# A change to a kernel

A Trainium2 kernel in raw Bass. Each change is traced through the code before it is run; then its result is given, and at the end why.

## The inputs

From the reference program:

~~~python
D_MODEL = 1024
BATCH = 1
SEQ = 512
DEPTH = 1
HEAD_DIM = 64
D_ATTN = D_MODEL // 2
D_RWKV = D_MODEL - D_ATTN
D_MIX = D_ATTN + D_RWKV
N_ATTN_HEADS = D_ATTN // HEAD_DIM
N_RWKV_HEADS = D_RWKV // HEAD_DIM
DILATED_BRANCHES = ((128, 1), (512, 4), (2048, 16))
Q_BLOCK = 128
LORA_DECAY = 32
LORA_AAA = 32
LORA_MV = 32
LORA_GATE = 96
D_FF = 4 * D_MODEL
NORM_EPS = 1e-6
GN_EPS = 64e-5
N_SHIFT = 3 * D_RWKV + LORA_DECAY + LORA_AAA + LORA_GATE
N_COLS_FIRST = 3 * D_ATTN + N_SHIFT
N_COLS_REST = N_COLS_FIRST + LORA_MV
N_ATTN_HEADS_2 = 8
ATTN_WIDTH = N_ATTN_HEADS_2 * HEAD_DIM
POOL_WIDTH = D_MODEL - ATTN_WIDTH
POOL_WINDOWS = (2, 4, 8, 16)
N_POOL_GROUPS = len(POOL_WINDOWS)
POOL_GROUP = POOL_WIDTH // N_POOL_GROUPS
IN_WIDTH = 3 * ATTN_WIDTH + POOL_WIDTH
MOBA_BLOCK = 256
MOBA_TOPK = 3
QUERY_CHUNK = 32
D_FF_2 = 4 * D_MODEL
EPS = 1e-6
_drawn_inputs = setup_inputs
def setup_inputs(seed=0):
    out = dict(first_inputs(seed))
    for name, value in second_inputs(seed + 1).items():
        if name != "x":
            out[name + "_2"] = value
    return out
def setup_inputs(seed=0):
    import zlib
    import numpy as np
    out = dict(_drawn_inputs(seed))
    spreads = {}
    factors = {'decay_up': 4.921,
     'aaa_a0': 3.62,
     'gn_w': 3.133,
     'gn_b': 8.0,
     'norm_mix_2': 7.107,
     'pool_scale_2': 21.851,
     'norm_mlp_2': 19.055,
     'norm_final_2': 7.401}
    for name, (base, spread) in spreads.items():
        noise = np.random.default_rng([zlib.crc32(name.encode()), seed]).standard_normal(out[name].shape)
        drawn = base * np.exp(spread * noise) if base else spread * noise
        out[name] = __import__('jax').numpy.asarray(drawn.astype(out[name].dtype))
    for name, factor in factors.items():
        out[name] = (out[name] * factor).astype(out[name].dtype)
    return out
~~~

## The kernel

This version passes the check below. Parts that the changes do not touch are left out, as marked.

~~~python
from contextlib import ExitStack
import numpy as np
import concourse.bass as bass
from concourse import mybir
F32 = mybir.dt.float32
F32R = mybir.dt.float32r
I32 = mybir.dt.int32
ALU = mybir.AluOpType
ACT = mybir.ActivationFunctionType
AX = mybir.AxisListType.X
P = 128
S = 512
TT = S // P
D = 1024
KT = D // P
H = 8
# ... lines 17 to 23 left out
NB = S // P
# ... lines 25 to 44 left out
def program(nc, a, out):
    with ExitStack() as ctx:
# ... lines 47 to 54 left out
        with ExitStack() as s:
# ... lines 56 to 58 left out
            PT1 = r("PT1", [P, 2, S])
# ... lines 60 to 62 left out
            osq1 = r("osq1", [P, H])
            r("w_hi_rest", [P, 2 * KT * GW - 2 * S - 10 * H])
            On1 = r("On1", [P, TT, 512])
# ... lines 66 to 78 left out
        eps = sb("eps", [P, 3])
# ... lines 80 to 150 left out
        with ExitStack() as s:
            r = held(s)
            r("below_attention", [P, 2 * HP * S + TT * 512])
            bias = r("bias", [P, H, S])
            m_hi = r("m_hi", [P, HP, S], F32R)
            m_lo = r("m_lo", [P, HP, S], F32R)
            upad = r("upad", [P, 2, 16 + S])
            uT = r("uT", [P, HP, S])
            wpool = r("wpool", [P, 4, P])
            rcnt = r("rcnt", [P, 4, 16])
            early = r("early", [P, 16])
            negmax2 = r("negmax2", [P, 4 * H])
            rowsum2 = r("rowsum2", [P, 4 * H])
            rinv2 = r("rinv2", [P, 4 * H])
        with ExitStack() as s:
            r = held(s)
            r("below_y", [P, HP * S])
            y_hi = r("y_hi", [P, HP, S], F32R)
            y_lo = r("y_lo", [P, HP, S], F32R)
        xs = xn[:, :, :].rearrange("q t (b s) -> q (t b) s", s=S)
        bonus, gT = xs[:, 0:HP, :], xs[:, HP:2 * HP, :]
        gpost = hsq[:, :, :].rearrange("q a s -> q (a s)")
        gpre = tmp[:, 2:4, :].rearrange("q a s -> q (a s)")
        hn = (tmp[:, 0:2, :].rearrange("q a s -> q (a s)"), hn_odd[:, :])
        yw = yT[:, :, :].rearrange("q (t b) s -> q t (b s)", t=TT)
        block_hi = w_hi[:, :, :, :].rearrange("q s k n -> q (s k n)")
        block_lo = w_lo[:, :, :, :].rearrange("q s k n -> q (s k n)")
        S1, S2, S4 = by_rows(hn_odd[:, 0:S]), by_rows(hn_odd[:, S:2 * S]), by_rows(rstd[:, :])
        Z2 = tmp[:, :, :].rearrange("q (a e) s -> q a e s", e=2)
        PT2 = hsq
        scratch, junk0 = krkv[:, 8:12, :], krkv[:, 12:14, :].rearrange("q a s -> q (a s)")
        eE, eD = xwa[:, :], xag[:, :]
        eI, lx, nrm = (lora_up[:, n, :] for n in range(3))
        WU = tmp[:, 0:2, :].rearrange("q a (h n) -> q (a h) n", n=2 * N)
        Mt = tmp[:, 2:4, :].rearrange("q s (h n) -> q s h n", n=CH)
        Tm, Qm = (hsq[:, n, :].rearrange("q (h n) -> q h n", n=CH) for n in range(2))
        yc = rstd[:, :].rearrange("q (h n) -> q h n", n=N)
        ps = ctx.enter_context(nc.psum_tensor("ps", [P, 8, S], F32))
        kap, rkv = krkv[:, 0:HP, :], krkv[:, HP:4 * HP, :]
        rk, vy = rkv[:, 0:2 * HP, :], rkv[:, 2 * HP:3 * HP, :]
        kr = krkv[:, 0:2 * HP, :].rearrange("q (a p) t -> q p a t", a=2)
        names = (
            "consts_built", "page_loaded", "page_turned", "par_ready", "lora_loaded", "wpool_loaded",
            "gain_loaded", "part_squared", "pre_ready", "sd_ready", "x_rows_ready", "hn_ready", "rows_turned", "slot_free",
            "yg_ready", "hhi_ready",
            "hlo_ready", "w_hi_ready", "w_lo_ready", "mm_done", "tile_evacuated", "shifted", "squared", "square_f32",
            "lora_act", "lora_mm", "lora_evacuated", "kk_sq", "kk_ss", "kk_norm",
            "cum_ready", "lx_ready", "decays_ready", "kk_ready", "prep_pool",
            "bonus_in", "bonus_sum", "prep_done", "gates_folded", "scaled", "la_done", "la_masked", "ka_done", "ka_masked",
            "v_turned", "v_ready", "kap_turned", "kap_ready", "kt_turned", "kt_ready", "bt_turned", "bt_ready",
            "gv_done", "gv_ready", "r0_ready", "t_ready", "m_ready", "q_done", "q0_ready", "q1_ready", "dt_done",
# ... lines 202 to 208 stand in the diff
        sm = {n: sem(n) for n in names}
        w_in = [sem("w_in_even"), sem("w_in_odd")]
        x_in = [sem(f"x_in{c}") for c in range(TT)]
        blk = ctx.enter_context(nc.Block())
        def at(value, i=None, per=0):
            return value if i is None else i * per + value
        def cols(name, i=0, n=1):
            base = PAGE[name][0]
            if isinstance(i, int):
                return par[:, base + i:base + i + n]
            return par[:, bass.ds(i + base, n)]
        def block(t, i):
            return t.rearrange("p h (b t) -> p h b t", t=P)[:, :, i, :]
        def four(x, n=4):
            return x.unsqueeze(1).broadcast_to([P, n, P])
        G_LORA, G_RKV, G_QK1, G_V1, G_OUT1, G_FFN1 = 0, 1, 7, 11, 13, 17
        T_LORA, T_RKV, T_QK1, T_V1, T_OUT1, T_FFN1 = 0, 2, 14, 22, 26, 34
        G_U2, G_IN2, G_OUT2, G_FFN2 = 49, 51, 57, 61
        T_U2, T_IN2, T_OUT2, T_FFN2 = 98, 102, 114, 122
        IN2 = (("qk", 0), ("v", 0), ("qk", 1), ("v", 1), ("qk", 2), ("qk", 3))
        PAIR_AT = (0, 8, 24, 32)
        RKV = (4, 0, 8, 6, 2, 10)
        PREP_IN = (G_RKV + 3, G_RKV + 5, G_QK1 + 1, G_QK1 + 3)
        N_MIX1, N_FFN1, N_MIX2, N_FFN2 = range(4)
        S_MIX1, S_FFN1, S_MIX2, S_FFN2, S_FINAL = 0, 4, 12, 20, 24
        Q_FFN1, Q_MIX2, Q_FFN2, Q_FINAL = 0, 12, 24, 32
        H_MIX1, H_OUT1, H_FFN1, H_MIX2, H_OUT2, H_FFN2 = (8 * n for n in range(6))
        A11, A12, SUM2, SUM1, SUM3, SUM4, A22 = range(7)
        def seven(q):
            return range(4 if q else 0)
        def seventh(b, q, u):
            return 12 * b + 4 * (q - 1) + u
        def group(b, q, u):
            return (G_FFN1, G_FFN2)[b] + 8 * q + u
        def tile_at(b, q, u):
            return (T_FFN1, T_FFN2)[b] + 16 * q + 2 * u
        def square_at(b, q, u):
            return 32 * b + 8 * q + 2 * u
        def done(g):
            return 2 * g + 5 * sum(group(b, q, u) < g for b in range(2) for q in range(4) for u in seven(q))
        def block_free(b, q, u, n):
            g = group(b, q, u)
            if u == 0:
                return done(g - 1 if n < SUM3 else g)
            return done(g - 1) + (0 if n == A22 else n + 1)
        def blocks(w, u, n, count=1):
            at_ = (n + (u % 2 if n == A22 else 0) + 4) % 8 * S
# ... lines 256 to 286 left out
        def _(sp):
# ... lines 288 to 340 left out
            sp.wait_ge(sm["o_turned"], HP)
# ... lines 342 to 384 left out
        def _(pe):
# ... lines 386 to 732 left out
                for pair in (crossed_first[0:2], crossed_first[2:4]):
                    for p in range(HP):
                        for c, e in pair:
                            m = mm(ps[half[c], b + e, p * N:(p + 1) * N], LA[i % 2][half[c], e, p, 1, :], WU[half[c], e * HP + p, N:2 * N],
                                   start=False, stop=False, skip_group_check=True)
                m.then_inc(sm["y_local"], 1)
                pe.wait_ge(sm["y_local"], i + 1)
                for p in range(HP):
                    for e, c in ((0, 0), (1, 1), (0, 1), (1, 0)):
                        m = mm(ps[half[c], b + e, p * N:(p + 1) * N], Yt[half[e], p, c, :], Sc[half[e], (2 * i + c) % 3, p, :],
                               start=False, stop=p == HP - 1, skip_group_check=True)
                m.then_inc(sm["y_done"], 1)
            def turn_output(i, b):
                pe.wait_ge(sm["yn_ready"], i + 1)
                for p in range(HP):
                    m = nc.tensor.transpose(ps[:, b, p * P:(p + 1) * P], yc[:, 2 * p:2 * p + 2, :].rearrange("q e n -> q (e n)"),
                                            ident[:, :])
                m.then_inc(sm["yn_turned"], 1)
            def scores(n):
                p, t = n // TT, n % TT
                after("max_ready", 2 * n)
                for e in range(2):
                    mm(ps[:, 4 + e, 0:(t + 1) * P], qkT[half[e], p, t * P:(t + 1) * P], qkT[half[e], HP + p, 0:(t + 1) * P],
                       start=True, stop=True).then_inc(sm["s_done"], 1)
            def turn_weights(m):
                n, e = m // 2, m % 2
                pe.wait_ge(sm["p_ready"], m + 1)
                after("pt_ready", m)
                for j in range(n % TT + 1):
                    k = nc.tensor.transpose(ps[:, 6, j * P:(j + 1) * P], Z1[:, n % 2, e, j * P:(j + 1) * P], ident[:, :])
                k.then_inc(sm["p_turned"], 1)
            def values(m):
                p, t, e = m // 8, m // 2 % TT, m % 2
                if m % 8 == 0:
                    after("o1_ready", p)
                pe.wait_ge(sm["pt_ready"], m + 1)
                for j in range(t + 1):
                    k = mm(ps[:, 7, e * 256 + t * N:e * 256 + (t + 1) * N], PT1[:, m % 2, j * P:(j + 1) * P],
                           Vn[:, j, p * P + e * N:p * P + (e + 1) * N], start=j == 0, stop=j == t)
                k.then_inc(sm["pv_done"], 1)
            def turn_mix(c):
                pe.wait_ge(sm["o_scaled"], TT)
                after("mix_f32", c - 1)
                for t in range(TT):
                    k = nc.tensor.transpose(ps[:, 4 + c % 2, t * P:(t + 1) * P], On1[:, t, c * P:(c + 1) * P], ident[:, :])
                k.then_inc(sm["o_turned"], 1)
            def attend(m):
                if m < 4 * H:
# ... lines 781 to 789 stand in the diff
                pe.wait_ge(sm["mix_f32"], HP)
                pe.wait_ge(sm["o1_ready"], HP)
                pe.wait_ge(sm["hlo_ready"], H_OUT1 + HP)
                for q in range(2):
                    row_product(ps[:, 4 + u, q * GW:(q + 1) * GW], rows(2 * b + q), g, 0, h_hi, h_lo, True, False,
                                own=q == 0, ks=range(HP))
            def out_second(u):
                g, b = G_OUT1 + u // 2, u % 2
                for q in range(2):
                    c = 2 * b + q
                    for k in range(HP, KT):
                        pe.wait_ge(sm["hlo_ready"], H_OUT1 + HP + (1, 1, 2, 3 + (k - HP) // 2)[c])
                        m = row_product(ps[:, 4 + u, q * GW:(q + 1) * GW], rows(c), g, -HP, y_hi, y_lo, False, k == KT - 1,
                                        ks=range(k, k + 1))
                m.then_inc(sm["mm_done"], 1)
            def beside(i, n):
                if n == 0:
                    key_values(i)
                if n == 1 and i:
                    pe.wait_ge(sm["gv_ready"], i + 1)
                    solve(i - 1, 2)
                if n == 2 and i:
                    carry(i - 1, 2)
                if n == 3 and i:
                    receive(i - 1, 2)
                if n == 4 and i:
                    grow(i - 1, 2)
                    advance(i - 1, 0, 2)
                if n == 5 and i:
                    advance(i - 1, 1, 2)
                    if i > 1:
                        turn_output(i - 2, 2)
                if n == 6 and i:
                    after("y_scaled", i - 1)
                    outputs(i - 1, 2)
                if n == 7 and i + 1 < NB:
                    after("yc_ready", i)
                    pe.wait_ge(sm["gv_ready"], i + 1)
                    gram(i + 1, bh, "la_done")
                if n == 8 and i + 1 < NB:
                    pe.wait_ge(sm["la_masked"], 2 * i + 4)
                    gram(i + 1, rk[:, HP:2 * HP, :], "ka_done")
# ... lines 832 to 839 stand in the diff
            scores(0)
            gram(0, bh, "la_done")
            pe.wait_ge(sm["la_masked"], 2)
            gram(0, rk[:, HP:2 * HP, :], "ka_done")
            pe.wait_ge(sm["ka_masked"], 2)
            turn_values(0)
            for i in range(NB):
                for l in range(nl):
                    m = 2 * (nl * i + l)
                    double(i, l)
                    if m // 2 + 1 < 2 * H:
                        scores(m // 2 + 1)
                    beside(i, 2 * l)
                    attend(m)
                    update(i, l)
                    beside(i, 2 * l + 1)
                    attend(m + 1)
                if i + 1 < NB:
                    pe.wait_ge(sm["v_ready"], i + 2)
                    pe.wait_ge(sm["kap_ready"], i + 2)
                else:
                    pe.wait_ge(sm["yc_ready"], i)
                turn_keys(i)
# ... lines 863 to 868 stand in the diff
            receive(NB - 1, 2)
            grow(NB - 1, 0)
            advance(NB - 1, 0, 0)
            advance(NB - 1, 1, 0)
            outputs(NB - 1, 2)
            out_first(2)
            pe.wait_ge(sm["y_scaled"], NB - 1)
            out_first(3)
            turn_output(NB - 1, 0)
            def scores2(m):
                p, t = m // 8, m // 2 % TT
                pe.wait_ge(sm["max_ready"], 4 * H + m)
                if m == 0:
                    pe.wait_ge(sm["hlo_ready"], H_OUT2 + HP)
                if t == 0:
                    pe.wait_ge(sm["tile_evacuated"], T_IN2 + 2 * IN2.index(("qk", p)) + 2)
                for e in range(2):
                    mm(ps[:, 4 + e, 0:(t + 1) * P], qkT[half[e], p, t * P:(t + 1) * P], qkT[half[e], HP + p, 0:(t + 1) * P],
                       start=True, stop=True).then_inc(sm["s_done"], 1)
            def turn_weights2(m):
                n, e = m // 2, m % 2
                pe.wait_ge(sm["p_scaled"], m + 1)
                pe.wait_ge(sm["pt_ready"], 4 * H + m)
                for j in range(n % TT + 1):
                    k = nc.tensor.transpose(ps[:, 6, j * P:(j + 1) * P], Z2[:, n % 2, e, j * P:(j + 1) * P], ident[:, :])
                k.then_inc(sm["p_turned"], 1)
            def values2(n):
                p, t = n // TT, n % TT
                if t == 0:
                    pe.wait_ge(sm["tile_evacuated"], T_IN2 + 2 * IN2.index(("v", p // 2)) + 2)
                    if 0 < p < 3:
                        pe.wait_ge(sm["mix_f32"], HP + p)
                    if p == 3:
                        pe.wait_ge(sm["hlo_ready"], H_OUT2 + HP + p)
                pe.wait_ge(sm["pt_ready"], 4 * H + 2 * n + 2)
                for j in range(t + 1):
                    for e in range(2):
                        k = mm(ps[half[e], 7, t * P:(t + 1) * P], Vn[:, j, p * P + e * N:p * P + (e + 1) * N],
                               PT2[:, e, j * P:(j + 1) * P], start=j == 0, stop=j == t)
                k.then_inc(sm["pv_done"], 1)
            def tick(n):
                m = half_step(n)
                if m is not None and m % 2 == 0:
                    scores2(m)
                m = half_step(n - 2)
                if m is not None:
                    turn_weights2(m)
# ... lines 916 to 918 left out
            def pooled(g):
                pe.wait_ge(sm["window_ready"], g + 1)
                if g >= 2:
                    pe.wait_ge(sm["hlo_ready"], H_OUT2 + g - 1)
                mm(ps[:, 6 + g % 2, :], wpool[:, g, :], uT[:, g, :], start=True, stop=True).then_inc(sm["pooled"], 1)
# ... lines 924 to 962 left out
            def in_and_attention():
                channels(0, None)
                pe.wait_ge(sm["wpool_loaded"], 16)
                pooled(0)
                pooled(1)
                tokens(1, None)
                pooled(2)
                pooled(3)
# ... lines 971 to 1002 left out
        def _(act):
            af = nc.scalar.activation
            def split(g, i=None, per=0, n=GW):
# ... lines 1006 to 1008 left out
                af(w_hi[:, g % 2, :, 0:n], w_raw[:, g % 2, :, 0:n], ACT.Copy).then_inc(sm["w_hi_ready"], 1)
            def evacuate(g, j, tile, dst, i=None, per=0, func=ACT.Copy, scale=1.0, bank=None):
                act.wait_ge(sm["mm_done"], at(done(g) + j + 1, i, 2 * per))
                af(dst, ps[:, tile % 4 if bank is None else bank, :], func, scale=scale).then_inc(sm["tile_evacuated"], 1)
            def part(src, c, g):
                act.drain()
                af(hn[c % 2][:, 0:src.shape[-1]], src, ACT.Square, accum_out=ssq[:, c, g:g + 1]).then_inc(sm["part_squared"], 1)
            def root(c):
# ... lines 1017 to 1020 left out
                af(sd[:, c:c + 1], ssq[:, c, 3:4], ACT.Sqrt, bias=pre[:, c:c + 1], scale=1.0 / D).then_inc(sm["sd_ready"], 1)
            def second_root(n, c):
                act.wait_ge(sm["x_rows_ready"], 4 * (n - 1) + c + 1)
                af(hn[c % 2], xn[:, c, :], ACT.Square, accum_out=ssq[:, c, 0:1])
                act.drain()
                af(sd[:, TT + c:TT + c + 1], ssq[:, c, 0:1], ACT.Sqrt, bias=eps[:, 0:1], scale=1.0 / D).then_inc(sm["sd_ready"], 1)
            def upper(n, c):
                for b in range(2):
                    act.wait_ge(sm["rows_turned"], 8 * n + 2 * c + b + 1)
                    af(h_hi[:, 4 * b:4 * b + 4, rows(c)], by_k(ps[:, 4 + 2 * (c % 2) + b, :]), ACT.Copy).then_inc(sm["hhi_ready"], 1)
            roots = [0]
            def split_half(g, j):
                columns = slice(j * P, (j + 1) * P)
                af(w_hi[:, g % 2, :, columns], w_raw[:, g % 2, :, columns], ACT.Copy)\
# ... lines 1035 to 1063 left out
            def block_upper(b, q, u, n, src, count=1):
                act.wait_ge(sm["mm_done"], block_free(b, q, u, n + count - 1))
                return af(blocks(block_hi, u, n, count), src, ACT.Copy)
# ... lines 1067 to 1078 left out
            def copied(b, q, u, step):
# ... lines 1080 to 1082 left out
                af(half_slot(b, q, u, j, n), region(b, q, u, 0), ACT.Copy).then_inc(sm["u_ready"], 1)
# ... lines 1084 to 1093 left out
            def square_high(u, j):
                act.drain()
                af(a_hi[:, 2 * u + j, :], tmp[:, 2 * (u % 2) + j, :], ACT.Square).then_inc(sm["a_ready"], 1)
# ... lines 1097 to 1099 left out
            def upper_t(b, n):
# ... lines 1101 to 1105 left out
                af(th[:, (1, 0, 2, 3)[n]], src, ACT.Copy).then_inc(sm["t_hi"], 1)
            def down_upper(g, half):
# ... lines 1108 to 1110 left out
                m = af(w_hi[:, g % 2, k, :], w_raw[:, g % 2, k, :], ACT.Copy)
# ... lines 1112 to 1149 left out
            def ffn(b):
# ... lines 1151 to 1163 left out
                for q in range(4):
# ... lines 1165 to 1174 left out
                    for c in range(4 if q < 3 else 2):
# ... lines 1176 to 1181 left out
                        for j in range(2):
# ... lines 1183 to 1186 left out
                            elif q == 0 and b == 0:
                                act.wait_ge(sm["mm_done"], done(g + c) + j + 1)
                                af(yw[:, 2 * j:2 * j + 2, cols_of(c)], two(ps[:, (tile + 2 * c + j) % 4, :]), ACT.Copy)\
                                    .then_inc(sm["tile_evacuated"], 1)
                return tile + 4
            def first_root(c):
                act.wait_ge(x_in[c], 16)
                af(junk0, xn[:, c, :], ACT.Square, accum_out=ssq[:, c, 0:1])
                act.drain()
                af(sd[:, c:c + 1], ssq[:, c, 0:1], ACT.Sqrt, bias=eps[:, 0:1], scale=1.0 / D).then_inc(sm["sd_ready"], 1)
# ... lines 1197 to 1208 left out
            af(par[:, 0:PAGE_ROWS], ps[:, 3, 0:PAGE_ROWS], ACT.Copy).then_inc(sm["par_ready"], 1)
            for j in range(2):
                act.wait_ge(sm["mm_done"], j + 1)
                act.wait_ge(sm["consts_built"], 2)
                af(zraw[:, j, 1:S + 1], ps[:, j, :], ACT.Copy).then_inc(sm["tile_evacuated"], 1)
# ... lines 1214 to 1216 left out
            def lora(p):
                act.wait_ge(sm["lora_mm"], p + 1)
                af(kap[:, p, :], ps[:, 4, :], ACT.Sigmoid, bias=cols("decay_w0", p))
                af(bh[:, p, :], ps[:, 5, :], ACT.Sigmoid, bias=cols("aaa_a0", p))
                af(gT[:, p, :], ps[:, 6, :], ACT.Copy).then_inc(sm["lora_evacuated"], 1)
            def norm_square(p):
# ... lines 1223 to 1225 left out
                af(tmp[:, 0, :], rk[:, HP + p, :], ACT.Copy, scale=cols("k_k", p))
                act.drain()
                af(hsq[:, 0, :], tmp[:, 0, :], ACT.Square).then_inc(sm["kk_sq"], 1)
            def decays(p):
                act.wait_ge(sm["cum_ready"], p + 1)
                af(eD, tmp[:, 3, :], ACT.Exp, scale=-EXP_MHALF)
                af(eI, tmp[:, 3, :], ACT.Exp, scale=EXP_MHALF)
                act.wait_ge(sm["lx_ready"], p + 1)
                af(eE, lx, ACT.Exp, scale=-EXP_MHALF).then_inc(sm["decays_ready"], 1)
            def norm_root(p):
                act.wait_ge(sm["kk_ss"], p + 1)
                af(nrm, ps[:, 7, :], ACT.Sqrt).then_inc(sm["kk_norm"], 1)
            def tile_out(g, j):
# ... lines 1239 to 1242 left out
                else:
                    m = 2 * (g - G_QK1) + j
                    evacuate(g, j, tile, qkT[:, m, :], scale=qkscale[:, m // HP:m // HP + 1])
# ... lines 1246 to 1259 left out
            def natural_v(g, tile):
                for c in range(2):
                    split(g + c + 1)
                    for b in range(2):
                        act.wait_ge(sm["mm_done"], done(g + c) + b + 1)
                        af(Vn[:, 2 * b:2 * b + 2, c * GW:(c + 1) * GW],
                           ps[:, (tile + 2 * c + b) % 4, :].rearrange("p (t n) -> p t n", t=2), ACT.Copy)\
# ... lines 1267 to 1273 left out
            def turned_values(i):
                act.wait_ge(sm["v_turned"], i + 1)
                af(Vb[i % 2][:, :, :].rearrange("q (e p) n -> q p e n", e=2),
                   ps[:, 2, :].rearrange("q (p e n) -> q p e n", e=2, n=N), ACT.Copy).then_inc(sm["v_ready"], 1)
                act.wait_ge(sm["kap_turned"], i + 1)
                af(KG[i % 2][:, :, 0:N].rearrange("q (e p) n -> q p e n", e=2),
                   ps[:, 3, :].rearrange("q (p e n) -> q p e n", e=2, n=N), ACT.Copy).then_inc(sm["kap_ready"], 1)
            def turned_keys(i):
                act.wait_ge(sm["kt_turned"], i + 1)
                af(ktn[:, :, :].rearrange("q (e p) n -> q p e n", e=2),
                   ps[:, 2, :].rearrange("q (p e n) -> q p e n", e=2, n=N), ACT.Copy).then_inc(sm["kt_ready"], 1)
                act.wait_ge(sm["bt_turned"], i + 1)
                af(btn[:, :, :].rearrange("q (e p) n -> q p e n", e=2),
                   ps[:, 3, :].rearrange("q (p e n) -> q p e n", e=2, n=N), ACT.Copy).then_inc(sm["bt_ready"], 1)
            def key_values(i):
                act.wait_ge(sm["gv_done"], i + 1)
                af(KG[i % 2][:, :, N:2 * N].rearrange("q (e p) n -> q e p n", e=2),
                   pair(2, 256).rearrange("q e (p n) -> q e p n", n=N), ACT.Copy).then_inc(sm["gv_ready"], 1)
            def solved(i, b):
                act.wait_ge(sm["wu_done"], i + 1)
                for e in range(2):
                    af(WU[:, e * HP:(e + 1) * HP, :], ps[:, b + e, :].rearrange("q (p n) -> q p n", n=2 * N), ACT.Copy,
                       scale=-1.0).then_inc(sm["wu_ready"], 1)
            def carried(i, b):
                act.wait_ge(sm["f_done"], i + 1)
                for e in range(2):
                    q = slice(64 * e, 64 * e + 64)
                    af(Fb[q, :, :, q], ps[q, b:b + 2, 0:256].rearrange("q c (p n) -> q c p n", n=N), ACT.Copy)\
                        .then_inc(sm["f_ready"], 1)
            def output(i, b):
                act.wait_ge(sm["y_done"], i + 1)
                if i:
                    act.wait_ge(sm["yn_turned"], i)
                af(yc[:, :, :].rearrange("q (p e) n -> q e p n", e=2), pair(b, 256).rearrange("q e (p n) -> q e p n", n=N),
                   ACT.Copy).then_inc(sm["yc_ready"], 1)
                act.drain()
                if i:
                    act.wait_ge(sm["y_ready"], i)
                af(ysq[:, :, :], yc[:, :, :], ACT.Square, scale=N ** -0.5).then_inc(sm["ysq_ready"], 1)
            def weights(m):
                n, e = m // 2, m % 2
                w = (n % TT + 1) * P
                at_ = m // 8 * 8 + e * TT + n % TT
                act.wait_ge(sm["max_ready"], m + 1)
                af(Z1[:, n % 2, e, 0:w], Z1[:, n % 2, e, 0:w], ACT.Exp, bias=negmax1[:, m:m + 1], scale=-1.0,
                   accum_out=rowsum1[:, at_:at_ + 1]).then_inc(sm["p_ready"], 1)
            def turned_weights(m):
                w = (m // 2 % TT + 1) * P
                act.wait_ge(sm["p_turned"], m + 1)
# ... lines 1323 to 1335 stand in the diff
            def attend(m):
                if m < 4 * H:
# ... lines 1338 to 1349 stand in the diff
                        af(h_hi[:, c, :], qkT[:, c, :], ACT.Copy).then_inc(sm["hhi_ready"], 1)
            def beside(i, n):
                if n == 0:
                    key_values(i)
                if n == 1 and i:
                    solved(i - 1, 2)
                if n == 2 and i:
                    carried(i - 1, 2)
                if n == 6 and i:
                    output(i - 1, 2)
                if n == 9 and i + 1 < NB:
                    turned_values(i + 1)
            weights(0)
            weights(1)
            turned_values(0)
            for i in range(NB):
                for l in range(nl):
                    n = nl * i + l
                    act.wait_ge(sm["q_done"], n + 1)
                    af(Qm[:, 0:HP, :], ps[:, 0, 0:256].rearrange("q (p t) -> q p t", t=CH), ACT.Copy).then_inc(sm["q0_ready"], 1)
                    beside(i, 2 * l)
                    attend(2 * n)
                    beside(i, 2 * l + 1)
                    attend(2 * n + 1)
                    if i == 0 and l < HP:
                        af(bonus[:, l, :], bonus[:, l, :], ACT.Identity, bias=cols("gn_b", l)).then_inc(sm["gates_folded"], 1)
                turned_keys(i)
            def upper_output(p, columns, blocks):
                act.wait_ge(sm["y_ready"], blocks)
                af(y_hi[:, p, columns], vy[:, p, columns], ACT.Copy).then_inc(sm["hhi_ready"], 1)
            solved(NB - 1, 2)
            upper_output(slice(0, HP), slice(0, 2 * P), 2)
            upper_output(slice(0, HP), rows(2), 3)
            carried(NB - 1, 0)
            split(G_OUT1 + 1)
            output(NB - 1, 2)
            act.wait_ge(sm["var_ready"], NB)
            af(yrs[:, :], var[:, :], ACT.Sqrt).then_inc(sm["yrs_ready"], 1)
            def weights2(m):
                n, e = m // 2, m % 2
                w = (n % TT + 1) * P
                act.wait_ge(sm["max_ready"], 4 * H + m + 1)
                af(Z2[:, n % 2, e, 0:w], Z2[:, n % 2, e, 0:w], ACT.Exp, bias=negmax2[:, m:m + 1], scale=-1.0,
                   accum_out=rowsum2[:, m:m + 1]).then_inc(sm["p_ready"], 1)
            def turned_weights2(m):
                w = (m // 2 % TT + 1) * P
                act.wait_ge(sm["p_turned"], 4 * H + m + 1)
                act.wait_ge(sm["pv_done"], 4 * H + m // 2)
                af(PT2[:, m % 2, 0:w], ps[:, 6, 0:w], ACT.Copy).then_inc(sm["pt_ready"], 1)
            def tick(n):
# ... lines 1400 to 1405 left out
                if n in (11, 19):
                    p = (n - 11) // 8
                    act.wait_ge(sm["pv_done"], 4 * H + TT * (p + 1))
                    af(qkT[:, p, :], ps[:, 7, :], ACT.Copy).then_inc(sm["mix_f32"], 1)
                if n in (33, 34):
                    act.wait_ge(sm["mm_done"], done(G_OUT2))
                    af(h_hi[:, n - 33, :], qkT[:, n - 33, :], ACT.Copy).then_inc(sm["hhi_ready"], 1)
                if n in (35, 43):
                    p = 2 + (n - 35) // 8
                    act.wait_ge(sm["pv_done"], 4 * H + TT * (p + 1))
                    af(h_hi[:, p, :], ps[:, 7, :], ACT.Copy).then_inc(sm["hhi_ready"], 1)
            def mixed(n, j):
                kind, p = IN2[n]
                g, tile = G_IN2 + n, T_IN2 + 2 * n
                if kind == "qk":
                    evacuate(g, j, tile + j, qkT[:, j * HP + p, :], scale=(-N ** -0.5, 1.0)[j])
                else:
                    act.wait_ge(sm["mm_done"], done(g) + j + 1)
                    af(Vn[:, 2 * j:2 * j + 2, p * GW:(p + 1) * GW], two(ps[:, (tile + j) % 4, :]), ACT.Copy)\
                        .then_inc(sm["tile_evacuated"], 1)
            def in_and_attention():
# ... lines 1427 to 1432 left out
                for g in range(4):
                    act.wait_ge(sm["pooled"], g + 1)
                    af(m_hi[:, g, :], ps[:, 6 + g % 2, :], ACT.Copy, scale=cols("pool_scale_2", g)).then_inc(sm["hhi_ready"], 1)
# ... lines 1436 to 1486 left out
        def _(dve):
# ... lines 1488 to 1495 left out
            def inverse(at_, count):
                dve.wait_ge(sm["sd_ready"], count)
                v.reciprocal(sd[:, at_:at_ + 1], sd[:, at_:at_ + 1])
# ... lines 1499 to 1755 left out
            def prep_normed(p):
# ... lines 1757 to 1759 left out
                v.reciprocal(nrm, nrm)
# ... lines 1761 to 1814 left out
            def decay(i, c):
                n = 2 * i + c
                v.tensor_tensor(Sd[:, :, :], Sc[:, n % 3, :, :], dC[:, :, n:n + 1].broadcast_to([P, HP, N]), ALU.mult)
                dve.drain()
            def advanced(i, c, b):
                n = 2 * i + c
                dve.wait_ge(sm["x_done"], n + 1)
                v.tensor_tensor(Sc[:, (n + 1) % 3, :, :], Sd[:, :, :], ps[:, b + c, 0:256].rearrange("q (p n) -> q p n", n=N), ALU.add)\
                    .then_inc(sm["s_ready"], 1)
                dve.drain()
            def variance(i):
                dve.wait_ge(sm["ysq_ready"], i + 1)
                v.tensor_reduce(var[:, :], ysq[:, :, :], AX, ALU.add)
                dve.drain()
                v.tensor_scalar(var[:, :], var[:, :], GN_EPS, None, ALU.add).then_inc(sm["var_ready"], 1)
            def normalised(i):
                dve.wait_ge(sm["yrs_ready"], i + 1)
                if i + 1 == NB:
                    v.reciprocal(yrs[:, :], yrs[:, :])
                    dve.drain()
                v.tensor_tensor(yc[:, :, :], yc[:, :, :], yrs[:, :].unsqueeze(2).broadcast_to([P, H, N]), ALU.mult)\
                    .then_inc(sm["yn_ready"], 1)
            def scaled_output(i, b):
                dve.wait_ge(sm["yn_turned"], i + 1)
                v.tensor_tensor(ysq[:, :, :].rearrange("q h n -> q (h n)").rearrange("q (p t) -> q p t", t=P),
                                ps[:, b, :].rearrange("q (p t) -> q p t", t=P), gT[:, :, i * P:(i + 1) * P], ALU.mult)\
                    .then_inc(sm["y_scaled"], 1)
            def biased(m):
                n, e = m // 2, m % 2
                t = n % TT
                w = (t + 1) * P
                dve.wait_ge(sm["s_done"], m + 1)
                if m > 3:
                    dve.wait_ge(sm["p_turned"], m - 3)
                v.tensor_tensor_reduce(out=Z1[:, n % 2, e, 0:w], in0=lncount[:, (TT - 1 - t) * P:S], in1=ps[:, 4 + e, 0:w],
                                       scale=1.0, scalar=3.0e38, op0=ALU.add, op1=ALU.min, accum_out=negmax1[:, m:m + 1])\
                    .then_inc(sm["max_ready"], 1)
            def pair_output(p):
                dve.wait_ge(sm["pv_done"], 8 * p + 8)
                v.reciprocal(rinv1[:, :], rowsum1[:, 8 * p:8 * p + 8])
                dve.drain()
                v.tensor_tensor(On1[:, :, p * P:(p + 1) * P].rearrange("q t (e n) -> q e t n", e=2),
                                ps[:, 7, :].rearrange("q (e t n) -> q e t n", e=2, n=N),
                                rinv1[:, :].rearrange("q (e t) -> q e t", e=2).unsqueeze(3).broadcast_to([P, 2, TT, N]), ALU.mult)\
                    .then_inc(sm["o1_ready"], 1)
            def attend(m):
                if m + 2 < 4 * H:
# ... lines 1862 to 1874 stand in the diff
                if n == 3 and i:
                    received(i - 1, 2)
                    decay(i - 1, 0)
                if n == 4 and i:
                    advanced(i - 1, 0, 2)
                    decay(i - 1, 1)
                if n == 5 and i:
                    advanced(i - 1, 1, 2)
                    if i > 1:
                        scaled_output(i - 2, 2)
                if n == 1 and i > 1:
# ... lines 1886 to 1901 stand in the diff
            masked(0, LA, "la_done", "la_masked")
            masked(0, KA, "ka_done", "ka_masked")
            first_inverse(0)
            for i in range(NB):
                for l in range(nl):
                    n = nl * i + l
                    dve.wait_ge(sm["q_done"], n + 1)
                    v.tensor_copy(Qm[:, HP:H, :], ps[:, 1, 0:256].rearrange("q (p t) -> q p t", t=CH)).then_inc(sm["q1_ready"], 1)
                    beside(i, 2 * l)
                    attend(2 * n)
                    dve.wait_ge(sm["dt_done"], n + 1)
                    dt = ps[:, 0:2, 0:256]
                    if l < nl - 1:
                        t = Tm[:, :, :].rearrange("q (e p) t -> q e (p t)", e=2)
                        v.tensor_tensor(t, t, dt, ALU.subtract).then_inc(sm["t_ready"], 1)
                        dve.drain()
                        v.transpose(Rm[i % 2][:, :, :].rearrange("q h t -> q (h t)"), Tm[:, :, :].rearrange("q h t -> q (h t)"))\
                            .then_inc(sm["r_turned"], 1)
                    else:
                        r = Rm[i % 2][:, :, :].rearrange("q (e p) t -> q e (p t)", e=2)
                        v.tensor_tensor(r, r, dt, ALU.subtract).then_inc(sm["r_final"], 1)
                    beside(i, 2 * l + 1)
                    attend(2 * n + 1)
            def lower_output(n, p, columns):
                dve.wait_ge(sm["hhi_ready"], H_OUT1 + HP + n)
                v.tensor_tensor(y_lo[:, p, columns], vy[:, p, columns], y_hi[:, p, columns].bitcast(F32), ALU.subtract)\
# ... lines 1928 to 1933 stand in the diff
            decay(NB - 1, 1)
            advanced(NB - 1, 1, 0)
            split(G_OUT1 + 1)
            variance(NB - 1)
            normalised(NB - 1)
            scaled_output(NB - 1, 0)
            dve.drain()
            v.tensor_tensor(vy[:, :, rows(3)], ysq[:, :, :].rearrange("q h n -> q (h n)").rearrange("q (p t) -> q p t", t=P),
                            bonus[:, :, rows(3)], ALU.add).then_inc(sm["y_ready"], 1)
            dve.drain()
            for p in range(2):
                lower_output(3 + p, slice(2 * p, 2 * p + 2), rows(3))
            def biased2(m):
                n, e = m // 2, m % 2
                p, t = n // TT, n % TT
                w = (t + 1) * P
                if m == 0:
                    dve.wait_ge(sm["bias_built"], 1)
                dve.wait_ge(sm["s_done"], 4 * H + m + 1)
                if m > 3:
                    dve.wait_ge(sm["p_turned"], 4 * H + m - 3)
                v.tensor_tensor_reduce(out=Z2[:, n % 2, e, 0:w], in0=bias[:, 2 * p + e, (TT - 1 - t) * P:S], in1=ps[:, 4 + e, 0:w],
                                       scale=1.0, scalar=3.0e38, op0=ALU.add, op1=ALU.min, accum_out=negmax2[:, m:m + 1])\
                    .then_inc(sm["max_ready"], 1)
            def scaled2(m):
                n, e = m // 2, m % 2
                w = (n % TT + 1) * P
                dve.wait_ge(sm["p_ready"], 4 * H + m + 1)
                v.reciprocal(rinv2[:, m:m + 1], rowsum2[:, m:m + 1])
                dve.drain()
                v.tensor_scalar(Z2[:, n % 2, e, 0:w], Z2[:, n % 2, e, 0:w], rinv2[:, m:m + 1], None, ALU.mult)\
                    .then_inc(sm["p_scaled"], 1)
            def lower_mix(p, src):
                dve.wait_ge(sm["hhi_ready"], H_OUT2 + HP + p + 1)
                v.tensor_tensor(h_lo[:, p, :], src, h_hi[:, p, :].bitcast(F32), ALU.subtract).then_inc(sm["hlo_ready"], 1)
            def tick(n):
                m = half_step(n)
                if m is not None:
                    biased2(m)
                m = half_step(n - 1)
                if m is not None:
                    scaled2(m)
                if n in (33, 34):
                    lower_mix(n - 33, qkT[:, n - 33, :])
                if n in (35, 43):
                    lower_mix(2 + (n - 35) // 8, ps[:, 7, :])
            def window(g):
# ... lines 1981 to 1992 left out
                v.tensor_tensor(uT[:, g, 0:16], early[:, :], uT[:, g, 0:16], ALU.subtract).then_inc(sm["window_ready"], 1)
# ... lines 1994 to 2028 left out
            v.reciprocal(rcnt[:, :, :], rcnt[:, :, :])
# ... lines 2030 to 2069 left out
        def _(pool):
# ... lines 2071 to 2082 left out
            g_.memset(eps[:, 0:1], RMS_EPS)
            g_.memset(eps[:, 1:2], GN_EPS)
            g_.memset(eps[:, 2:3], N ** -0.5)
# ... lines 2086 to 2279 left out
            for h in range(H):
                m = g_.tensor_scalar(bias[:, h, :], delta[:, :], float(2.0 ** (-8.0 * (h + 1) / H)), None, ALU.mult)
# ... lines 2282 to 2300 left out
~~~

## The check

Each version is built for the chip and then run in the instruction-level simulator with its race detector on. The run must end, and the outputs must be finite and agree with the reference within bounds. A version can fail by a data race, a semaphore race, a deadlock, NaN or inf, wrong values, a read of memory that it has not written, or a refusal by the build. The simulator fills memory that was never written with NaN and refuses most reads of bytes that still belong to an earlier tile.

## Change 1, to the kernel above

~~~diff
--- before.py
+++ after.py
@@ -202,7 +202,7 @@
             "r_turned", "r_final", "wu_done", "wu_ready", "f_done", "f_ready", "yt_done", "yt_ready", "x_done", "s_ready",
             "y_local", "y_done", "yc_ready", "ysq_ready", "var_ready", "yrs_ready", "yn_ready", "yn_turned", "y_scaled", "y_ready",
             "bias_built", "p_scaled", "s_done", "max_ready", "p_ready", "p_turned", "pt_ready",
-            "pv_done", "o1_ready", "o_sd", "o_scaled", "o_turned", "mix_f32", "window_ready", "pooled",
+            "pv_done", "o1_ready", "o_sd", "o_root", "o_scaled", "o_turned", "mix_f32", "window_ready", "pooled",
             "wb_hi", "wb_lo", "half_hi", "half_lo", "d_hi", "s_sum", "u_ready", "c_added", "a_ready", "t_sum", "t_pool", "t_hi", "t_lo",
             "out_ready", "stored",
         )
@@ -781,9 +781,9 @@
                     turn_weights(m)
                 if 0 < m <= 4 * H:
                     values(m - 1)
-                if 35 <= m < 37:
-                    turn_mix(2 * (m - 35))
-                    turn_mix(2 * (m - 35) + 1)
+                if 37 <= m < 39:
+                    turn_mix(2 * (m - 37))
+                    turn_mix(2 * (m - 37) + 1)
             def out_first(u):
                 g, b = G_OUT1 + u // 2, u % 2
                 pe.wait_ge(sm["w_lo_ready"], g + 1)
@@ -832,8 +832,6 @@
                 if n == 9 and i + 1 < NB:
                     pe.wait_ge(sm["ka_masked"], 2 * i + 4)
                     turn_values(i + 1)
-                if n == 9 and i + 1 == NB:
-                    turn_output(i - 1, 7)
             pe.wait_ge(sm["tile_evacuated"], T_OUT1)
             pe.wait_ge(sm["prep_done"], HP + 1)
             pe.wait_ge(sm["prep_pool"], HP + 1)
@@ -863,6 +861,7 @@
             pe.wait_ge(sm["kt_ready"], NB)
             pe.wait_ge(sm["bt_ready"], NB)
             solve(NB - 1, 2)
+            turn_output(NB - 2, 7)
             out_first(0)
             carry(NB - 1, 0)
             out_first(1)
@@ -1323,13 +1322,18 @@
                 if m > 1:
                     act.wait_ge(sm["pv_done"], m - 1)
                 af(PT1[:, m % 2, 0:w], ps[:, 6, 0:w], ACT.Copy).then_inc(sm["pt_ready"], 1)
-            def mix_norm():
+            def mix_squares(t):
                 act.wait_ge(sm["o1_ready"], HP)
                 act.wait_ge(sm["pv_done"], 4 * H)
+                for c in range(t, t + 2):
+                    af(PT1[:, c % 2, :], On1[:, c, :], ACT.Square, accum_out=osq1[:, c:c + 1])
+                    act.drain()
+            def mix_norm():
+                af(osq1[:, 0:TT], osq1[:, 0:TT], ACT.Sqrt, bias=eps[:, 0:1], scale=1.0 / 512).then_inc(sm["o_sd"], 1)
+            def mix_scaled():
+                act.wait_ge(sm["o_root"], 1)
                 for t in range(TT):
-                    af(PT1[:, t % 2, :], On1[:, t, :], ACT.Square, accum_out=osq1[:, t:t + 1])
-                    act.drain()
-                af(osq1[:, 0:TT], osq1[:, 0:TT], ACT.Sqrt, bias=eps[:, 0:1], scale=1.0 / 512).then_inc(sm["o_sd"], 1)
+                    af(On1[:, t, :], On1[:, t, :], ACT.Copy, scale=osq1[:, t:t + 1]).then_inc(sm["o_scaled"], 1)
             def turned_mix(c):
                 act.wait_ge(sm["o_turned"], c + 1)
                 af(qkT[:, c, :], ps[:, 4 + c % 2, :], ACT.Copy, scale=cols("attn_out_gain", c)).then_inc(sm["mix_f32"], 1)
@@ -1338,12 +1342,16 @@
                     turned_weights(m)
                 if m + 2 < 4 * H:
                     weights(m + 2)
-                if m == 33:
+                if m in (33, 34):
+                    mix_squares(2 * (m - 33))
+                if m == 34:
                     mix_norm()
-                if 35 <= m < 37:
-                    turned_mix(2 * (m - 35))
-                    turned_mix(2 * (m - 35) + 1)
-                if m == 37:
+                if m == 36:
+                    mix_scaled()
+                if 37 <= m < 39:
+                    turned_mix(2 * (m - 37))
+                    turned_mix(2 * (m - 37) + 1)
+                if m == 39:
                     act.drain()
                     act.wait_ge(sm["y_done"], NB - 1)
                     for c in range(HP):
@@ -1862,13 +1870,10 @@
                     biased(m + 2)
                 if m and m % 8 == 0 and m <= 4 * H:
                     pair_output(m // 8 - 1)
-                if m == 34:
+                if m == 35:
                     dve.wait_ge(sm["o_sd"], 1)
-                    v.reciprocal(osq1[:, 0:TT], osq1[:, 0:TT])
-                    dve.drain()
-                    for t in range(TT):
-                        v.tensor_scalar(On1[:, t, :], On1[:, t, :], osq1[:, t:t + 1], None, ALU.mult).then_inc(sm["o_scaled"], 1)
-                if m == 38:
+                    v.reciprocal(osq1[:, 0:TT], osq1[:, 0:TT]).then_inc(sm["o_root"], 1)
+                if m == 39:
                     for c in range(HP):
                         lower(H_OUT1, c, qkT[:, c, :])
             def beside(i, n):
@@ -1886,16 +1891,14 @@
                     normalised(i - 2)
                 if n == 7 and i + 1 < NB:
                     masked(i + 1, LA, "la_done", "la_masked")
-                if n == 8 and i:
+                if n == 8 - (i + 1 == NB) and i:
                     variance(i - 1)
-                if n == 8 and i + 1 == NB:
+                if n == 9 and i + 1 == NB:
                     normalised(i - 1)
                 if n == 8 and i + 1 < NB:
                     masked(i + 1, KA, "ka_done", "ka_masked")
                 if n == 9 and i + 1 < NB:
                     first_inverse(i + 1)
-                if n == 9 and i + 1 == NB:
-                    scaled_output(i - 1, 7)
             v.memset(Sc[:, 0, :, :], 0.0).then_inc(sm["s_ready"], 1)
             biased(0)
             biased(1)
@@ -1928,6 +1931,7 @@
                     .then_inc(sm["hlo_ready"], 1)
             lower_output(1, slice(0, HP), slice(0, 2 * P))
             lower_output(2, slice(0, HP), rows(2))
+            scaled_output(NB - 2, 7)
             received(NB - 1, 2)
             decay(NB - 1, 0)
             advanced(NB - 1, 0, 0)
~~~

### Trace

1. The hunks in order.
   - Names: adds semaphore `o_root`.
   - PE `attend`: `turn_mix` moves from m=35,36 to m=37,38 (On1, banks 4 and 5, `o_turned`).
   - PE `beside`: `turn_output(i - 1, 7)` leaves n==9 of the last i. It returns after `solve(NB - 1, 2)` as `turn_output(NB - 2, 7)` (yc, bank 7, `yn_ready`, `yn_turned`).
   - ACT: the squares are split into `mix_squares(t)` (PT1, On1, osq1), followed by `mix_norm` and the new `mix_scaled` (On1 in place, `o_root`, `o_scaled`).
   - ACT `attend`: squares at 33 and 34, root at 34, scaling at 36, `turned_mix` at 37 and 38, h_hi at 39.
   - DVE `attend`: at m==35 only the reciprocal, incrementing `o_root`; `lower` moves to 39.
   - DVE `beside`: for i=3, `variance(2)` moves to n=7 and `normalised(2)` to n=9; `scaled_output(2, 7)` leaves n=9.
   - DVE tail: `scaled_output(NB - 2, 7)` is placed after the two `lower_output` calls.

2. Loop bounds. S=512 gives NB=4 and TT=4. `beside` uses n=0..9 with calls at `2 * l` and `2 * l + 1`, so nl=5. Attend indices are therefore 0..39, and i=3 covers m=30..39. The definitions of nl and HP are left out. HP=4 agrees with `if 37 <= m < 39` covering c=0..3. Index 39 is reached.

3. Are the squares safe on On1 and PT1? At m=33 `mix_squares(0)` waits `o1_ready` 4 and `pv_done` 32. PE `values(31)` runs in attend(32), and DVE `pair_output(3)` runs in its attend(32), so On1 is written and PT1 is no longer read. Calls t=0 and t=2 cover c=0,1 and c=2,3, and each square is followed by `act.drain()`. The Sqrt at m=34 thus reads four finished sums; the last drain closes that.

4. Is the new scaling ordered? DVE at m=35 waits `o_sd` 1 and increments `o_root` on its reciprocal. ACT at m=36 runs `act.wait_ge(sm["o_root"], 1)` and then four Copies. The scale is a `[P, 1]` SBUF operand, which the Trainium skill's ScalarE page gives as a per-partition pointer scale. Each Copy increments `o_scaled`, making 4, and PE waits `sm["o_scaled"], TT`. The semaphore wait orders DVE's osq1 write before ACT's read, so no drain is needed there.

5. Do the moved mix steps block inside the loop? ACT attend(36) follows `beside(3, 6)`, whose `output(2, 2)` needs `y_done` 3 from PE's `beside(3, 6)`. PE issues that before its attend(37), where it first waits `o_scaled`. DVE attend(35) needs `o_sd` from ACT attend(34), which comes earlier. `turn_mix(2)` waits on `mix_f32` from `turned_mix` at ACT attend(37). The dependencies all run forward.

6. h_hi at m=39: ACT drains, waits `y_done` 3, already met at n=6, and increments `hhi_ready` for each of 4 columns. DVE attend(39) runs `lower` on those; its body is left out, but its producer is ACT attend(39), which needs nothing from a later DVE instruction. No loop arises here.

7. `variance(2)` at n=7 waits `ysq_ready` 3, incremented by ACT `output(2, 2)` at n=6. That call needs `yn_turned` 2 and `y_ready` 2, which concern blocks 0 and 1; `turn_output(1, 2)` and `scaled_output(1, 2)` run at i=3, n=5. `normalised(2)` at n=9 waits `yrs_ready` 3; the producer for blocks before the last is not printed. With that root supplied, `yn_ready` reaches 3.

8. PE tail: `solve(3, 2)`, then `turn_output(2, 7)` waits `yn_ready` 3 and raises `yn_turned` to 3. Bank 7 was last read by `pair_output(3)`; `out_first(0)`'s wait on `o1_ready` now comes after this write, but `turn_mix` at m=37 had already waited `o_scaled`, and ACT reached `o_scaled` only after `o1_ready` 4. Bank 7 is therefore free.

9. DVE tail. The new order is `lower_output(1, slice(0, HP), slice(0, 2 * P))`, `lower_output(2, slice(0, HP), rows(2))`, `scaled_output(NB - 2, 7)`. Can the second call start before the third? `lower_output(2, ...)` waits `hhi_ready` at H_OUT1 + HP + 2 = 8 + 4 + 2 = 14. Through m=39 the count is 12. ACT's `upper_output(slice(0, HP), slice(0, 2 * P), 2)` makes 13, and `upper_output(slice(0, HP), rows(2), 3)` makes 14.

10. The call that makes 14 first runs `act.wait_ge(sm["y_ready"], blocks)` with blocks=3. What gives `y_ready` 3? The count is one per block: `output(i)` waits `y_ready` i before overwriting ysq; the first upper call waits 2 for columns 0..2P, and the second waits 3 for rows(2). The fourth is DVE's own add for rows(3). The increment for block 2 sits in left-out lines, but its vy value needs the product that `scaled_output(2)` writes into ysq before incrementing `y_scaled`.

11. Is `scaled_output(2)` issued anywhere earlier? At n=5, `if i > 1: scaled_output(i - 2, 2)` handles blocks 0 (i=2) and 1 (i=3) only. The old n==9 call is deleted, so `y_scaled` stands at 2 when the loop ends. The only call for block 2 is the new tail line.

12. The cycle: DVE `lower_output(2)` waits for `hhi_ready` 14; ACT's second `upper_output` waits for `y_ready` 3; `y_ready` 3 needs `y_scaled` 3; that comes from DVE's `scaled_output(2, 7)`, queued behind `lower_output(2)`. The VectorE queue is strict FIFO per the Trainium skill's PSUM page, so the later call cannot pass the waiting one. In the old order `scaled_output(2, 7)` ran at n=9, before either lower call.

13. Could another producer break it? An unseen increment of `y_ready` to 3 without block 2 would let `upper_output` read vy before it is written, contrary to what the wait value means. ACT also cannot skip on, because its own stream stops at that wait, ahead of `carried(3, 0)`. PE then starves: its `out_first(3)` is guarded by `y_scaled` NB-1=3.

14. Weighing: the mix-norm rearrangement in steps 3 to 6 holds up on the printed lines. The tail cycle does not depend on the schedule and is met before any output is produced. The only unseen link is the block-2 `y_ready` producer, fixed by data flow. The forecast is that DVE and ACT wait on each other for ever after the loop.

Verdict before the run: it deadlocks (chance of passing: 3 in 100).

### Result

The version deadlocked.

~~~text
DeadlockException: Deadlock detected!
simulate(): machine quiescent with 48 timeline(s) still parked — deadlock:
  core 0 I-11529: parked on SemWait { wait: SyncWait { sync_type: semaphore, id: 180, ant_name: Some("y_ready"), wait_mode: sem_ge_imm, wait_value: Some(3), wait_reg: None }, receive_overhead_ns: 8 }
  core 0 I-127: parked on SemWait { wait: SyncWait { sync_type: semaphore, id: 118, ant_name: Some("w_lo_ready"), wait_mode: sem_ge_imm, wait_value: Some(15), wait_reg: None }, receive_overhead_ns: 0 }
  core 0 I-13726: parked on SemWait { wait: SyncWait { sync_type: semaphore, id: 115, ant_name: Some("hhi_ready"), wait_mode: sem_ge_imm, wait_value: Some(14), wait_reg: None }, receive_overhead_ns: 7 }
  core 0 I-15525: parked on SemWait { wait: SyncWait { sync_type: semaphore, id: 179, ant_name: Some("y_scaled"), wait_mode: sem_ge_imm, wait_value: Some(3), wait_reg: None }, receive_overhead_ns: 35 }
[cut]
~~~

## Trying a fix

Steps 9 to 12 found this fault. In the message, `y_ready` 3 parked matches ACT's second `upper_output`, `hhi_ready` 14 matches DVE's `lower_output(2, ...)`, and `y_scaled` 3 needs the `scaled_output(NB - 2, 7)` behind it. The list is cut. Moving that call one line up suffices and keeps it in the tail.

~~~diff
--- before.py
+++ after.py
@@ -1931,6 +1931,6 @@
                     .then_inc(sm["hlo_ready"], 1)
             lower_output(1, slice(0, HP), slice(0, 2 * P))
+            scaled_output(NB - 2, 7)
             lower_output(2, slice(0, HP), rows(2))
-            scaled_output(NB - 2, 7)
             received(NB - 1, 2)
             decay(NB - 1, 0)
~~~

`scaled_output(NB - 2, 7)` now waits only for `yn_turned` 3, which PE gives after `solve(NB - 1, 2)`. It then raises `y_scaled` to 3, likely giving `y_ready` 3, and ACT can reach `hhi_ready` 14. No count changes. ACT's `output(NB - 1, 2)` waits for `yn_turned` 3 and `y_ready` 3 before reusing `yc` and `ysq`, and `out_first(3)` waits before reusing bank 7. The left-out `yrs_ready` producer and memory aliases remain the main risk, a small one. Chance of passing: 90 in 100.

The patched version passed the check.

The run confirms that one moved line ends the deadlock, and `beside`'s later calls and the mix-norm hunks pass with it in the simulator; nothing was run on a chip. It proves no hunk alone. The patch cures the fault, adds no wait and gives up no part of the change. Restoring the call at `n == 9` would also break this cycle but take back part of the change; that was not run, and PE's `turn_output(NB - 2, 7)` would still come only after `solve(NB - 1, 2)`, whose waits are left out. The links to `y_ready` and `yrs_ready` were guesses at left-out lines.

## Why change 1 failed

The rule that decides the case is that the VectorE queue is strict FIFO, from the Trainium skill's PSUM page: a call queued behind a parked wait cannot supply what that wait needs. Before the change the call at `n == 9` of the last block ran before the tail, which protected these lines.

A chip would hang as well: the count that each of the two engines waits for depends on an instruction queued behind the other's wait.

The trace in hindsight. The forecast of a deadlock was right. Steps 9 to 12 decided it.

Step 13 is right that ACT stops ahead of `carried(3, 0)` and that `y_scaled` 3 guards `out_first(3)`, but the printed code does not establish that PE gets as far as that guard: the last `f_ready` increments come from `carried(3, 0)`, and the PE lines that may wait for them are left out.

Steps 10 and 13 rested on the left-out `y_ready` line, step 7 on the left-out `yrs_ready` producer, and step 2 on left-out definitions. The result settles the first doubt in substance. The mix-norm steps 3 to 6 are supported by the patched version, which keeps those lines and passes.

To carry over. When a call that produces a semaphore count is moved later on an in-order engine queue, check every wait now ahead of it on that queue, following it through the other engines to see whether it needs that count.
